# A change to a kernel

A Trainium2 kernel in raw Bass. Each change is traced through the code before it is run; then its result is given, and at the end why.

## The inputs

From the reference program:

~~~python
D_MODEL = 1024
BATCH = 1
SEQ = 2048
DEPTH = 2
EPS = 1e-6
S5_WIDTH = D_MODEL
S5_GROUP = 16
S5_GROUPS = S5_WIDTH // S5_GROUP
S5_STATE = 64
S5_CHUNK = 128
M_WIDTH = D_MODEL
M_HEADS = 4
M_HEAD_DIM = M_WIDTH // M_HEADS
M_CONV = 4
M_CHUNK = 128
A_HEAD_DIM = 64
A_HEADS = D_MODEL // A_HEAD_DIM
A_KV_HEADS = A_HEADS // 4
A_WINDOW = 128
ROPE_THETA = 500000.0
ROPE_DIM = A_HEAD_DIM // 4
EVEN_IN = 2 * S5_WIDTH + 2 * M_WIDTH
EVEN_OUT = S5_WIDTH + M_WIDTH
A_Q = A_HEADS * A_HEAD_DIM
A_KV = A_KV_HEADS * A_HEAD_DIM
ODD_IN = 2 * A_Q + 2 * A_KV
N_EVEN = (DEPTH + 1) // 2
N_ODD = DEPTH // 2
kernel_name = 'hybrid_s5_mlstm_swa_trunk'
F32 = jnp.float32
~~~

The reference program's inputs, by name, type and shape:

~~~text
x: float32 [1, 2048, 1024]
c: float32 [1, 1024]
positions: int32 [1, 2048]
ada_w: float32 [2, 1024, 3072]
ada_b: float32 [2, 3072]
norm_g: float32 [2, 1024]
ev_w_in: float32 [1, 1024, 4096]
s5_a_re: float32 [1, 64, 64]
s5_a_im: float32 [1, 64, 64]
s5_log_dt: float32 [1, 64]
s5_b_re: float32 [1, 64, 64, 16]
s5_b_im: float32 [1, 64, 64, 16]
s5_c_re: float32 [1, 64, 16, 64]
s5_c_im: float32 [1, 64, 16, 64]
s5_d: float32 [1, 1024]
s5_w_glu: float32 [1, 1024, 1024]
m_conv_w: float32 [1, 4, 1024]
m_conv_b: float32 [1, 1024]
m_wq: float32 [1, 4, 256, 256]
m_wk: float32 [1, 4, 256, 256]
m_wv: float32 [1, 4, 256, 256]
m_wo: float32 [1, 4, 256, 256]
m_w_if: float32 [1, 2048, 8]
m_b_if: float32 [1, 8]
m_norm_g: float32 [1, 4, 256]
m_skip: float32 [1, 1024]
ev_w_out: float32 [1, 2048, 1024]
od_w_in: float32 [1, 1024, 2560]
od_q_norm_g: float32 [1, 64]
od_k_norm_g: float32 [1, 64]
od_sinks: float32 [1, 16]
od_w_out: float32 [1, 1024, 1024]
~~~

## The kernel

This version passes the check below. Parts that the changes do not touch are left out, as marked.

~~~python
import math
from contextlib import ExitStack
import numpy as np
import concourse.bass as bass
from concourse import mybir
ALU = mybir.AluOpType
ACT = mybir.ActivationFunctionType
AX = mybir.AxisListType
F32 = mybir.dt.float32
F32R = mybir.dt.float32r
I32 = mybir.dt.int32
P = 128
D = 1024
KC = D // P
SEQ = 2048
TT = SEQ // P
NB = 4
BT = SEQ // NB
EPS = 1e-6
G = 64
GP = 16
NS = 64
CH = 8
NCH = SEQ // CH
KB = NCH // NB
MH = 4
HD = 256
MC = 128
NMC = SEQ // MC
AH = 16
AKV = 4
AD = 64
# ... lines 33 to 39 left out
ROWS = {}
# ... lines 41 to 43 left out
    ROWS[_name] = _at
# ... lines 45 to 47 left out
EBC, EBS, EAC, EAS, RAD = 640, 656, 672, 688, 704
# ... lines 49 to 73 left out
def exp_steps(nc, link, dst, x, n, r, whole):
    ts, stt = nc.vector.tensor_scalar, nc.vector.scalar_tensor_tensor
# ... lines 76 to 78 left out
    link(stt(out=r, in0=n, scalar=-0.693359375, in1=x, op0=ALU.mult, op1=ALU.add))
    link(stt(out=r, in0=n, scalar=0.693359375 - math.log(2.0), in1=r, op0=ALU.mult, op1=ALU.add))
# ... lines 81 to 85 left out
        link(stt(out=n, in0=n, scalar=1.0 / math.factorial(k), in1=r, op0=ALU.add, op1=ALU.mult))
    link(stt(out=dst, in0=n, scalar=1.0, in1=whole.bitcast(F32), op0=ALU.add, op1=ALU.mult))
class Core:
    pass
def names(nc, ctx):
# ... lines 91 to 93 left out
    def sem(name):
        m.sems.append(nc.alloc_semaphore(name=name))
# ... lines 96 to 104 left out
    m.u_d = dram("u_d", [D, NB, CH, KB])
    m.y_d = dram("y_d", [D, NB, CH, KB])
# ... lines 107 to 127 left out
    m.cols = ctx.enter_context(nc.sbuf_tensor("cols", [P, P], F32))
# ... lines 129 to 138 left out
class Tables:
    def __init__(self, m, ctx):
        self.size = 2 * G * (CH + 1) + 3 * G * CH + 4 * G * GP
        self.region = ctx.enter_context(m.nc.sbuf_tensor("s5_region", [P, self.size], F32))
        at = 0
# ... lines 144 to 153 left out
    tt = nc.vector.tensor_tensor
# ... lines 155 to 160 left out
def powers(nc, L, tab, tw, top):
    tt = nc.vector.tensor_tensor
    n = 1
    while n < top:
        wide = min(n, top - n)
        lo, hi = n + 1, n + 1 + wide
# ... lines 167 to 184 left out
def startup(m, a, t, xring):
    nc = m.nc
    with ExitStack() as ctx:
        sb = lambda n, s, d=F32: ctx.enter_context(nc.sbuf_tensor(n, s, d))
# ... lines 189 to 209 left out
        w_in = [m.sem(f"mod_w_in{k}") for k in range(KC)]
# ... lines 211 to 221 left out
        with nc.Block() as block:
            @block.sync
            def _(sp):
# ... lines 225 to 239 left out
                for k in range(KC // 2):
                    sp.dma_start(wr[k], wv[0, k]).then_inc(w_in[k], 16)
# ... lines 242 to 247 left out
                for k in range(KC // 2, KC):
                    sp.dma_start(wr[k], wv[0, k]).then_inc(w_in[k], 16)
# ... lines 250 to 254 left out
            def _(act):
# ... lines 256 to 260 left out
                nc.scalar.copy(m.cols[:], ps_v[:, 0:P]).then_inc(cols_ready, 1)
# ... lines 262 to 298 left out
            def _(pe):
# ... lines 300 to 319 left out
                for k in (0, 4):
                    for j in range(4):
                        pe.wait_ge(w_in[k + j], 16)
# ... lines 323 to 333 left out
            def _(v):
# ... lines 335 to 338 left out
                stt = nc.vector.scalar_tensor_tensor
# ... lines 340 to 416 left out
GQ = 4
def front(m, a, t, xring):
    nc = m.nc
    with ExitStack() as ctx:
        sb = lambda n, s, d=F32: ctx.enter_context(nc.sbuf_tensor(n, s, d))
# ... lines 422 to 440 left out
        w_in, w_hi, w_lo = m.sem("p1_w_in"), m.sem("p1_w_hi"), m.sem("p1_w_lo")
        g_done, g_read = m.sem("p1_done"), m.sem("p1_read")
# ... lines 443 to 454 left out
        with nc.Block() as block:
            @block.sync
            def _(sp):
                def weights(n):
                    if n:
                        sp.wait_ge(w_lo, n)
                    sp.dma_start(raw[:], w_cols[:, :, column(n):column(n) + P]).then_inc(w_in, 16)
# ... lines 462 to 494 left out
            def _(act):
# ... lines 496 to 513 left out
                def hi(n):
                    act.wait_ge(w_in, 16 * (n + 1))
                    if n >= 2:
                        act.wait_ge(g_done, unit(n - 2, NB - 1) + 1)
                    split_weights_hi(nc, act, raw, whl[n % 2]).then_inc(w_hi, 1)
                def out(n, b):
                    u = unit(n, b)
                    q = u % 2
                    act.wait_ge(g_done, u + 1)
# ... lines 523 to 557 left out
                for n in range(2, FRONT):
                    hi(n + 1)
# ... lines 560 to 567 left out
            def _(pool):
# ... lines 569 to 571 left out
                for i in range(G // GQ):
# ... lines 573 to 575 left out
                    v4 = lambda lo: pack[:, :, lo:lo + P].rearrange("p g (l q) -> p g l q", l=CH)
                    for lo, e, A, B in ((COC, qr, t.cx, t.cy), (COS, nq, t.cy, t.cx)):
                        pool_done.add(nc.gpsimd.tensor_tensor(tmq[0], x(e), c(A), ALU.mult))
                        done = pool_done.add(nc.gpsimd.tensor_tensor(tmq[1], x(qi), c(B), ALU.mult))
# ... lines 580 to 582 left out
                        nc.gpsimd.tensor_tensor(v4(lo), tmq[0], tmq[1], ALU.subtract).then_inc(out_mats, 1)
                        pool.wait_ge(out_mats, 2 * i + (1 if lo == COC else 2))
            @block.vector
            def _(v):
# ... lines 587 to 598 left out
                def parts(b, k):
# ... lines 600 to 604 left out
                    tt(m.hT[b][:, 1, k, :], f[e % 2], m.hT[b][:, 0, k, :].bitcast(F32), ALU.subtract).then_inc(split, 1)
                def lo(n):
                    v.wait_ge(w_hi, n + 1)
                    split_weights_lo(nc, raw, whl[n % 2]).then_inc(w_lo, 1)
                def circles(part):
                    eb = [small[:, :, 16 * j:16 * j + 16] for j in range(2)]
                    ea = [small[:, :, 32 + 16 * j:48 + 16 * j] for j in range(2)]
                    if part == 0:
# ... lines 613 to 628 left out
                        L(tt(ea[0][:, :, 1:2], w[0], w[1], ALU.subtract))
# ... lines 630 to 634 left out
                def natural(i):
                    g4 = slice(GQ * i, GQ * i + GQ)
                    back = lambda tab: tab[:, g4, CH - 1::-1].unsqueeze(3).broadcast_to([P, GQ, CH, GP])
                    ahead = lambda tab: tab[:, g4, 0:CH].unsqueeze(3).broadcast_to([P, GQ, CH, GP])
# ... lines 639 to 641 left out
                    for w, (o, A, B) in enumerate(((nx, t.btx, t.bty), (ny, t.bty, t.btx))):
# ... lines 643 to 646 left out
                        tt(o, *((o, tmp, ALU.subtract) if w else (tmp, o, ALU.add))).then_inc(nat_ready, 1)
                        v.wait_ge(nat_ready, 3 * i + 1 + w)
                    dve.add(tt(tmp, ahead(t.pw[0]), c(t.cx), ALU.mult))
                    if i:
                        v.wait_ge(k_done, i)
                    L(tt(kx, ahead(t.pw[1]), c(t.cy), ALU.mult))
                    tt(kx, tmp, kx, ALU.subtract).then_inc(nat_ready, 1)
                    v.wait_ge(nat_ready, 3 * i + 3)
                lo(0)
                for k in range(KC):
                    parts(0, k)
                lo(1)
# ... lines 659 to 665 left out
                lo(2)
                for n in range(2, FRONT):
                    lo(n + 1)
# ... lines 669 to 673 left out
            def _(pe):
# ... lines 675 to 683 left out
                def product(n, b, k):
# ... lines 685 to 695 left out
                    if k == KC - 1:
                        last.then_inc(g_done, 1)
# ... lines 698 to 731 left out
def split_weights_lo(nc, raw, w):
    return nc.vector.tensor_tensor(w[:, 1], raw[:], w[:, 0].bitcast(F32), ALU.subtract)
# ... lines 734 to 739 left out
def project2(m, a, t):
    nc = m.nc
    SL = 2 * NB
    LAST = SL * KC
    with ExitStack() as ctx:
        sb = lambda n, s, d=F32: ctx.enter_context(nc.sbuf_tensor(n, s, d))
# ... lines 746 to 750 left out
        at = [0]
        def cut(n):
            at[0] += n
            assert at[0] <= t.size
            return t.region[:, at[0] - n:at[0]]
# ... lines 756 to 767 left out
        py = ctx.enter_context(nc.psum_tensor("p2_y", [P, 2, NCH], F32))
        pgate = ctx.enter_context(nc.psum_tensor("p2_gate", [P, BT], F32))
        w_in, w_hi, w_lo = m.sem("p2_w_in"), m.sem("p2_w_hi"), m.sem("p2_w_lo")
        g_done, evac = m.sem("p2_done"), m.sem("p2_evacuated")
# ... lines 772 to 780 left out
        y_out = [m.sem(f"s5_y_out{j}") for j in range(2)]
        tab_ready, tab_free = m.sem("s5_tab_ready"), m.sem("s5_tab_free")
        table, step = Tally(m.sem("s5_table")), Tally(m.sem("p2_step"))
        w_cols = a["ev_w_in"][0].rearrange("(k p) n -> p k n", p=P)
        w2 = a["m_w_if"][0].rearrange("(h k p) n -> k p h n", h=2, p=P)
        section = lambda s: (s // 2) * P + (2 * D if s % 2 else D)
        SECS = 2 * KC
        def block_of(s):
            i, n = divmod(s, SL)
# ... lines 790 to 798 stand in the diff
                        sp.wait_ge(y_done, g - 3)
                    sp.dma_start(us[q].rearrange("r (b k) -> r b k", b=NB), u_rows(m.u_d, g)).then_inc(s5_in[q], 16)
                    sp.dma_start(wt[q][:], m.s5w_d[g]).then_inc(s5_in[q], 16)
                for g in range(3):
                    group(g)
                for s in range(LAST):
                    i, b, is_m, c = block_of(s)
                    if s % SL == 0:
                        if i >= 2:
                            sp.wait_ge(gate_done, i - 1)
                        sp.dma_start(wif[i % 2][:], w2[i]).then_inc(wif_in[i % 2], 16)
                    if b == 0 and s // NB + 1 < SECS:
                        if s:
                            sp.wait_ge(w_lo, s // NB)
                        at_col = section(s // NB + 1)
# ... lines 814 to 819 stand in the diff
                    i, b, is_m, c = block_of(s)
                    bank = pg[s % 4]
                    act.wait_ge(g_done, s + 1)
                    if is_m:
                        q = b
                        if i:
                            act.wait_ge(m_out[q], 16 * i)
# ... lines 827 to 833 left out
                        w0 = ROWS["conv_w"] + i
                        nc.scalar.activation(acc[c % 2], mb[q][:, 0:BT], ACT.Identity, scale=m.cols[:, w0:w0 + 1],
                                             bias=m.cols[:, ROWS["conv_b"] + i:ROWS["conv_b"] + i + 1]).then_inc(tapped, 1)
# ... lines 837 to 858 left out
                def y(g):
                    q = g % 2
                    act.wait_ge(y_done, g + 1)
                    if g >= 2:
                        act.wait_ge(y_out[q], 16 * (g // 2))
                    nc.scalar.copy(yo[q], py[:, q]).then_inc(y_read, 1)
                    act.wait_ge(y_read, g + 1)
                    act.dma_start(u_rows(m.y_d, g), yo[q].rearrange("r (b k) -> r b k", b=NB)).then_inc(y_out[q], 16)
                for s in range(LAST + 3):
                    if 1 <= s <= LAST:
                        evacuate(s - 1)
                    if s < LAST and s % NB == 2 and s // NB + 1 < SECS:
                        w = s // NB + 1
                        act.wait_ge(w_in, 16 * w)
                        if w >= 2:
                            act.wait_ge(g_done, NB * (w - 1))
                        split_weights_hi(nc, act, raw, whl[w % 2]).then_inc(w_hi, 1)
                    if 2 <= s < LAST + 2:
                        y(s - 2)
                    if 2 <= s < LAST + 2:
# ... lines 879 to 885 left out
                for j in range(2):
                    act.wait_ge(st_out[j], 16 * 2 * KC)
                    act.wait_ge(y_out[j], 16 * 4 * KC)
                act.wait_ge(gate_copied, NB)
            @block.gpsimd
            def _(pool):
                for g in range(LAST):
                    q, e = g % 4, g % 2
                    pool.wait_ge(s5_in[q], 32 * (g // 4 + 1))
                    hi = wt[q][:, EAC:EAC + 32].rearrange("p (a x) -> p a x", a=2).unsqueeze(3).broadcast_to([P, 2, 16, 16])
                    lo = lambda at_: wt[q][:, at_:at_ + 16].unsqueeze(1).unsqueeze(1).broadcast_to([P, 2, 16, 16])
                    v4 = lambda x: x.rearrange("p a (x y) -> p a x y", y=16)
                    table.add(nc.gpsimd.tensor_tensor(v4(pt), hi, lo(EBS), ALU.mult))
                    if g >= 2:
                        pool.wait_ge(z_ready, g - 1)
                    done = table.add(nc.gpsimd.tensor_tensor(v4(cs[e]), hi, lo(EBC), ALU.mult))
                    pool.wait_ge(table.sem, done)
                    nc.gpsimd.tensor_tensor(cs[e][:, 0], cs[e][:, 0], pt[:, 1], ALU.subtract).then_inc(tab_ready, 1)
# ... lines 904 to 906 left out
            def _(v):
                tt, stt = nc.vector.tensor_tensor, nc.vector.scalar_tensor_tensor
# ... lines 909 to 936 left out
                def taps(s):
# ... lines 938 to 942 left out
                    for j in range(1, 4):
                        w = ROWS["conv_w"] + KC * j + i
                        ins = stt(out=acc[c % 2], in0=cur[:, j:j + BT], scalar=m.cols[:, w:w + 1], in1=acc[c % 2],
# ... lines 946 to 950 left out
                for s in range(LAST + 3):
                    if s < LAST:
                        carry(s)
                        group(s)
                    if 1 <= s <= LAST:
                        taps(s - 1)
                    if s < LAST and s % NB == 2 and s // NB + 1 < SECS:
# ... lines 958 to 961 left out
            def _(pe):
                mm = nc.tensor.matmul
                def gemm(s):
# ... lines 965 to 970 left out
                    split_product(nc, pg[s % 4][:], lambda part, k: w[:, part, k, :], lambda part, k: x[:, part, k, :]).then_inc(g_done, 1)
# ... lines 972 to 994 left out
                for s in range(LAST + 2):
                    if s < LAST:
                        state(s)
                        gemm(s)
                    if s > SL and s % SL == 1:
                        gate(s // SL - 1)
                    if 1 <= s <= LAST:
                        y(s - 1)
def glu(m, a):
    nc = m.nc
    with ExitStack() as ctx:
# ... lines 1006 to 1012 stand in the diff
        ot = [sb(f"g_o{j}", [P, BT]) for j in range(2)]
        ps = [ctx.enter_context(nc.psum_tensor(f"g_ps{n}", [P, BT], F32)) for n in range(KC)]
        w_in = [m.sem(f"g_w_in{j}") for j in range(2)]
        w_hi, w_lo = m.sem("g_w_hi"), m.sem("g_w_lo")
        y_in, z_in = m.sem("g_y_in"), m.sem("g_z_in")
        y0_in = [m.sem(f"g_y0_in{p}") for p in range(KC // 2)]
        pre, gel, hi, lo = m.sem("g_pre"), m.sem("g_gelu"), m.sem("g_hi"), m.sem("g_lo")
        used, done, sig, gated, stored = m.sem("g_used"), m.sem("g_done"), m.sem("g_sigmoid"), m.sem("g_gated"), m.sem("g_final")
        out = [m.sem(f"g_out{j}") for j in range(2)]
        wv = a["s5_w_glu"][0].rearrange("(k p) n -> k p n", p=P)
        tiled = lambda d_: d_.rearrange("(k p) b j c -> b p k (j c)", p=P)
        yd = m.ys_d.rearrange("(b t) p k c -> k p b t c", b=NB)
# ... lines 1025 to 1031 stand in the diff
        def finish_block(act, b):
            if b + 1 < NB:
                for n in range(KC):
                    gelu(act, b + 1, n)
            for n in range(KC):
                act.wait_ge(done, b * KC + n + 1)
                if b:
                    act.wait_ge(gated, (b - 1) * KC + n + 1)
                nc.scalar.activation(sg[:, n], ps[n][:], ACT.Sigmoid).then_inc(sig, 1)
                if b == NB - 1 and n:
                    store(act, b, n - 1)
            for n in range(KC if b < NB - 1 else 0):
                store(act, b, n)
# ... lines 1045 to 1064 stand in the diff
                    parts(v, b + 1, k)
# ... lines 1066 to 1072 stand in the diff
                tt(ot[n % 2][:].rearrange("p (k j) -> p j k", j=CH), sg[:, n].rearrange("p (j k) -> p j k", j=CH),
                   zt[:, n].rearrange("p (j k) -> p j k", j=CH), ALU.mult).then_inc(stored, 1)
        with nc.Block() as block:
            @block.sync
            def _(sp):
                def y_and_u(b):
                    if b >= 2:
# ... lines 1080 to 1102 stand in the diff
                    if b + 1 < NB:
                        y_and_u(b + 1)
                    z(b)
                sp.wait_ge(w_lo, KC + 2)
                for j, name in enumerate(("m_wq", "m_wk", "m_wv", "m_wo")):
                    sp.dma_start(m.wide[:, 0:8 * HD].rearrange("p (k j e) -> p k j e", k=2, j=4)[:, :, j], a[name][0, 0].rearrange("(k p) e -> p k e", p=P)).then_inc(m.ahead, 16)
                for tile, d_ in zip(m.bridge, (m.xc_d, m.m_d)):
                    sp.dma_start(tile[:].rearrange("p (k t) -> p k t", k=2), d_[0:2 * P, 0:BT].rearrange("(k p) t -> p k t", p=P)).then_inc(m.ahead, 16)
                sp.wait_ge(pre, NB * KC)
                for k in range(4):
                    sp.dma_start(m.row[k], a["ev_w_out"][0, k * P:(k + 1) * P, :]).then_inc(m.ahead_w, 16)
# ... lines 1114 to 1120 stand in the diff
                    weights(k)
                for b in range(NB - 1):
                    finish_block(act, b)
# ... lines 1124 to 1130 stand in the diff
                    parts(v, 0, k)
                for b in range(NB - 1):
                    gate_block(v, b)
            @block.tensor
            def _(pe):
                def product(b, n, k):
                    w = lambda part: wg[:, part, k, n * P:(n + 1) * P]
                    nc.tensor.matmul(ps[n][:], w(0), gh[:, 0, k, :], start=(k == 0), stop=False)
                    nc.tensor.matmul(ps[n][:], w(0), gh[:, 1, k, :], start=False, stop=False)
                    return nc.tensor.matmul(ps[n][:], w(1), gh[:, 0, k, :], start=False, stop=(k == KC - 1))
                for b in range(NB - 1):
                    for k in range(KC):
                        if b == 0:
                            pe.wait_ge(w_lo, k + 3)
                        pe.wait_ge(lo, b * KC + k + 1)
# ... lines 1146 to 1153 left out
                for n in range(KC):
                    pe.wait_ge(sig, (NB - 2) * KC + n + 1)
                    for k in range(KC):
                        if n == 0:
                            pe.wait_ge(lo, (NB - 1) * KC + k + 1)
# ... lines 1159 to 1168 left out
class Gates:
    def __init__(self, m, a, ctx, bank):
        nc, self.m, self.a = m.nc, m, a
        R = self.R = MH * NMC
        sb = lambda n, s, d=F32: ctx.enter_context(nc.sbuf_tensor(n, s, d))
# ... lines 1174 to 1220 left out
    def vector(self, v, part):
# ... lines 1222 to 1224 left out
        tt, stt, ts = nc.vector.tensor_tensor, nc.vector.scalar_tensor_tensor, nc.vector.tensor_scalar
# ... lines 1226 to 1230 left out
        if part == 2:
            v.wait_ge(self.moved, 48)
            L(stt(out=w[0][:], in0=fr, scalar=-1.0, in1=fr, op0=ALU.mult, op1=ALU.min))
            exp_steps(nc, L, w[1][:], w[0][:], w[2][:], run[:], self.whole)
        if part == "2b":
# ... lines 1236 to 1240 left out
            for k in range(15, 1, -2):
                L(stt(out=w[2][:], in0=w[2][:], scalar=1.0 / k, in1=w[1][:], op0=ALU.add, op1=ALU.mult))
            L(stt(out=w[2][:], in0=w[2][:], scalar=1.0, in1=w[0][:], op0=ALU.add, op1=ALU.mult))
            L(ts(w[0][:], fr, 0.0, None, ALU.min))
            L(stt(out=w[0][:], in0=w[2][:], scalar=-2.0, in1=w[0][:], op0=ALU.mult, op1=ALU.add))
            L(nc.vector.memset(w[2][:], 1.0))
            L(nc.vector.tensor_tensor_scan(w[1][:], w[2][:], w[0][:], 0.0, ALU.mult, ALU.add))
            L(tt(q[:, 0, :], self.li, w[1][:], ALU.subtract))
# ... lines 1249 to 1255 left out
        if part == 6:
# ... lines 1257 to 1259 left out
            L(ts(q[:, 1, :], run[:], mcol[:, 0:1], -1.0, ALU.subtract, ALU.mult))
            L(ts(q[:, 2, :], q[:, 0, :], run[:, MC - 1:MC], None, ALU.subtract))
# ... lines 1262 to 1280 left out
def dense(m, a):
# ... lines 1282 to 1284 left out
    with ExitStack() as ctx:
        sb = lambda n, s, d=F32: ctx.enter_context(nc.sbuf_tensor(n, s, d))
        wo = sb("e_wout", [P, 2, KC, D], F32R)
        wo_raw = m.row
        wh = [sb(f"e_wh{j}", [P, 2, 2, 4, HD], F32R) for j in range(2)]
        wh_raw = m.wide[:, 0:8 * HD].rearrange("p (k j e) -> p k j e", k=2, j=4)
        x_raw, m_raw = (t[:].rearrange("p (k t) -> p k t", k=2) for t in m.bridge)
# ... lines 1292 to 1307 left out
        S = lambda names: (m.sem(f"e_{n}") for n in names.split())
        wh_in, wh_hi, wh_lo, x_in, u_hi, u_lo, u_done, g_done, g_read = S("wh_in wh_hi wh_lo x_in u_hi u_lo u_done g_done g_read")
# ... lines 1310 to 1312 left out
        wo_hi, wo_lo, y_in, y_hi, y_lo, t_done, gate_in, scaled, added = S("wo_hi wo_lo y_in y_hi y_lo t_done gate_in scaled added")
# ... lines 1314 to 1317 left out
        by_head = lambda d_: d_.rearrange("(h k p) (b t) -> h b p k t", k=2, p=P, b=NB)
# ... lines 1319 to 1321 left out
        with nc.Block() as block:
            @block.sync
            def _(sp):
# ... lines 1325 to 1333 left out
                def y(t):
                    if t:
                        sp.wait_ge(y_lo, t)
                    sp.dma_start(y_raw[:], m.ys_d[t]).then_inc(y_in, 16)
# ... lines 1338 to 1351 left out
                def next_inputs():
                    for j in range(4):
                        sp.wait_ge(st_out[j], 16 * 2 * (UNITS - NB + 1))
                    for tile, d_ in zip(m.row, (m.ck_d, m.cq_d)):
                        sp.dma_start(tile.rearrange("p (k t) -> p k t", k=KC), d_.rearrange("(k p) (c t) -> c p k t", p=P, t=MC)[0]).then_inc(m.ahead, 16)
                    sp.dma_start(m.gb[:], m.gb_d.rearrange("(h c) t -> c h t", h=MH)[0].partition_broadcast(P)).then_inc(m.ahead, 16)
                    sp.wait_ge(wh_lo, 2 * MH)
                    wide = m.wide[:].rearrange("p (h d) -> p h d", h=MH)
                    sp.dma_start(wide[:, :, 0:HD], m.vo_d[0][:, :, 0:HD]).then_inc(m.ahead, 16)
                    sp.dma_start(wide[:, :, HD + 1:], m.vo_d[0][:, :, HD:]).then_inc(m.ahead, 16)
# ... lines 1362 to 1389 left out
                for k in range(2):
                    sp.dma_start(m.bridge[k][:], next_wov[2 + k]).then_inc(m.ahead_w, 16)
# ... lines 1392 to 1397 left out
            def _(pool):
# ... lines 1399 to 1409 left out
                pool.wait_ge(m.ahead, 16 * 11)
                pool.wait_ge(causal_ready, 2)
                pool.wait_ge(gates.moved, 16)
                nc.gpsimd.tensor_tensor(m.pm0, m.causal[:].unsqueeze(1).broadcast_to([P, MH, MC]), m.gb[:], ALU.subtract).then_inc(masked, 1)
            @block.scalar
            def _(act):
                def head(h, j):
                    act.wait_ge(*((wh_in, 64 * h) if h else (m.ahead, 16 * 6)))
# ... lines 1418 to 1420 left out
                def unit(u):
                    act.wait_ge(*((x_in, 32 * u) if u else (m.ahead, 16 * 6)))
# ... lines 1423 to 1430 left out
                def y(t):
                    act.wait_ge(y_in, 16 * (t + 1))
# ... lines 1433 to 1440 left out
                def result(u, j):
# ... lines 1442 to 1444 left out
                    act.wait_ge(g_done, g + 1)
                    if g >= 4:
                        act.wait_ge(st_out[g % 4], 16 * (g // 4))
                    if j < 4:
                        if j < 2:
                            nc.scalar.activation(s, pg[g % 4][:], ACT.Copy, scale=HD ** -0.5).then_inc(g_read, 1)
# ... lines 1451 to 1454 left out
                    else:
                        s = stage[g % 4]
                        nc.scalar.activation(s[:, HD:2 * HD], pg[g % 4][:, HD:2 * HD], ACT.Sigmoid)
                        nc.scalar.copy(s[:, 0:HD], pg[g % 4][:, 0:HD]).then_inc(g_read, 1)
# ... lines 1459 to 1483 left out
            def _(v):
# ... lines 1485 to 1509 left out
                def residual(t):
# ... lines 1511 to 1517 left out
                    for n in range(2):
                        cols = slice(n * 512, (n + 1) * 512)
                        if t == LASTU:
                            v.wait_ge(t_done, t + 1 + n)
                        tt(up[:, cols], bank(t, n), gate[:, cols], ALU.mult).then_inc(scaled, 1)
                    for n in range(2):
                        cols = slice(n * 512, (n + 1) * 512)
                        v.wait_ge(scaled, 2 * t + n + 1)
                        tt(ht[t % 2][:, cols], ht[t % 2][:, cols], up[:, cols], ALU.add).then_inc(added, 1)
# ... lines 1527 to 1552 left out
            def _(pe):
# ... lines 1554 to 1558 left out
                def unit(u):
                    h = u // NB
                    w = wh[h % 2]
                    for j in range(8):
# ... lines 1563 to 1576 left out
                        last.then_inc(g_done, 1)
# ... lines 1578 to 1601 left out
def cell(m, a):
    nc = m.nc
    HW = HD + 1
    LAST = NMC - 1
    with ExitStack() as ctx:
        sb = lambda n, s, d=F32: ctx.enter_context(nc.sbuf_tensor(n, s, d))
# ... lines 1608 to 1634 left out
        S = lambda names: (m.sem(f"x_{n}") for n in names.split())
# ... lines 1636 to 1652 left out
        with nc.Block() as block:
            @block.sync
            def _(sp):
                def inputs(c):
# ... lines 1657 to 1668 left out
                    sp.dma_start(vo[j][:, :, 0:HD], m.vo_d[c][:, :, 0:HD]).then_inc(v_in[j], 16)
                    sp.dma_start(vo[j][:, :, HW:], m.vo_d[c][:, :, HD:]).then_inc(v_in[j], 16)
# ... lines 1671 to 1720 left out
            def _(pool):
                nc.gpsimd.memset(cst[:], 0.0).then_inc(made, 1)
                for j in range(2):
                    nc.gpsimd.memset(vo[j][:, :, HD:HW], 1.0).then_inc(made, 1)
                pool.wait_ge(made, 3)
                for c in range(1, NMC):
# ... lines 1727 to 1729 left out
                    nc.gpsimd.tensor_tensor(pm[c % 2][:], mask[:].unsqueeze(1).broadcast_to([P, MH, MC]), gb, ALU.subtract).then_inc(masked, 1)
            @block.scalar
            def _(act):
# ... lines 1733 to 1740 left out
                def first(c, h):
# ... lines 1742 to 1745 left out
                    nc.scalar.activation(kw[h % 2][:], KS[h % 2][:, 0:HD], ACT.Copy, scale=col(c, 2, h)).then_inc(kw_ready, 1)
# ... lines 1747 to 1750 left out
                def square(c, h):
                    act.wait_ge(hs_ready, seq(c, h) + 1)
                    nc.scalar.activation(ha[:, h, 0:HD], hs[c % 2][:, h], ACT.Square, accum_out=sm[c % 2][:, 2, h:h + 1]).then_inc(sq_ready, 1)
# ... lines 1754 to 1775 left out
                def norm(c):
# ... lines 1777 to 1781 left out
                    nc.scalar.activation(m.bridge[0][:], ht[c % 2], ACT.Square, accum_out=m.stat[:, 0, c // 4, c % 4:c % 4 + 1]).then_inc(h_squared, 1)
# ... lines 1783 to 1820 left out
            def _(v):
                def L(ins):
                    v.wait_ge(step.sem, step.add(ins))
                tt, stt, ts = nc.vector.tensor_tensor, nc.vector.scalar_tensor_tensor, nc.vector.tensor_scalar
                def weigh(c, h):
# ... lines 1826 to 1832 left out
                    tt(st[h % 2][:], KS[h % 2][:, HD:HD + MC], pm_of(c)[:, h, :], ALU.mult).then_inc(st_ready, 1)
                def state(c, h):
# ... lines 1835 to 1837 left out
                    stt(out=cst[:, h, 0], in0=cst[:, h, 0], scalar=d, in1=C0[:, 0:HW], op0=ALU.mult, op1=ALU.add).then_inc(c_ready, 1)
                    stt(out=cst[:, h, 1], in0=cst[:, h, 1], scalar=d, in1=C1[:, 0:HW], op0=ALU.mult, op1=ALU.add).then_inc(c_ready, 1)
                def output(c, h):
# ... lines 1841 to 1851 left out
                    if h == 0:
                        v.wait_ge(*((v_in[c % 2], 32 * ((c + 1) // 2)) if c else (m.ahead, 16 * 11)))
                        if c >= 2:
                            v.wait_ge(h_turned, 2 * c - 2)
                    stt(out=hs[c % 2][:, h], in0=ha[:, h, 0:HD], scalar=one(1), in1=vo[c % 2][:, h, HW:HW + HD], op0=ALU.mult, op1=ALU.mult).then_inc(hs_ready, 1)
                def variance(c):
                    v.wait_ge(sq_ready, seq(c, MH))
                    ts(sm[c % 2][:, 2], sm[c % 2][:, 2], 1.0 / HD, EPS, ALU.mult, ALU.add).then_inc(var_ready, 1)
# ... lines 1860 to 1883 left out
                def y_part(c):
                    v.wait_ge(y_hi, c + 1)
                    tt(yhl[:, 1], yf[:], yhl[:, 0].bitcast(F32), ALU.subtract).then_inc(y_lo, 1)
                def residual(c, n):
                    v.wait_ge(o_done, 2 * c + n + 1)
                    v.wait_ge(h_in[c % 2], 16 * (c // 2 + 1))
                    cols = ht[c % 2][:, n * 512:(n + 1) * 512]
                    tt(cols, cols, O[n][:], ALU.add).then_inc(added, 1)
                def out_weight(k):
                    v.wait_ge(wo_hi, k + 1)
                    tt(wo[:, 1, k, :], wo_raw[k % 4], wo[:, 0, k, :].bitcast(F32), ALU.subtract).then_inc(wo_lo, 1)
# ... lines 1895 to 1957 left out
            def _(pe):
                mm = nc.tensor.matmul
                def first(c, h):
                    i, j = seq(c, h), c % 2
                    if h == 0:
                        pe.wait_ge(*((c_in[j], 32 * ((c + 1) // 2)) if c else (m.ahead, 16 * 11)))
# ... lines 1964 to 1980 left out
                def second(c, h):
                    i, j = seq(c, h), c % 2
                    pe.wait_ge(kw_ready, i + 1)
                    if h == 0:
                        pe.wait_ge(*((v_in[j], 32 * ((c + 1) // 2)) if c else (m.ahead, 16 * 11)))
# ... lines 1986 to 2004 left out
                def outputs(c, n):
# ... lines 2006 to 2010 left out
                    cols = slice(n * 512, (n + 1) * 512)
# ... lines 2012 to 2053 left out
KINDS = ["z"] * 4 + ["k"] * 2 + ["q"] * 8 + ["v"] * 2 + ["z"] * 4
# ... lines 2055 to 2061 left out
def attend_in(m, a):
# ... lines 2063 to 2071 left out
    with ExitStack() as ctx:
        sb = lambda n, s, d=F32: ctx.enter_context(nc.sbuf_tensor(n, s, d))
# ... lines 2074 to 2101 left out
        S = lambda names: (m.sem(f"a_{n}") for n in names.split())
# ... lines 2103 to 2105 left out
        w_in, w_hi, w_lo, g_done, g_read = S("w_in w_hi w_lo g_done g_read")
# ... lines 2107 to 2125 left out
        with nc.Block() as block:
            @block.sync
            def _(sp):
                def weights(n):
                    if n:
                        sp.wait_ge(w_lo, n)
                    i = PART[n]
                    at = AH * AD + (AKV * AD if KINDS[n] == "v" else 0) + P * i
                    for x in range(2):
                        if KINDS[n] in "qz":
                            src = wq[i // 4 + (3 if KINDS[n] == "z" else 0), i % 4][:, :, x]
                        else:
                            src = wk[:, :, at + AD * x:at + AD * (x + 1)]
                        sp.dma_start(raw[:, :, AD * x:AD * (x + 1)], src).then_inc(w_in, 16)
# ... lines 2140 to 2189 left out
                sp.wait_ge(g_done, UNITS - 2)
# ... lines 2191 to 2197 left out
            def _(act):
# ... lines 2199 to 2208 left out
                def hi(n):
                    act.wait_ge(w_in, 32 * (n + 1))
                    if n >= 2:
                        act.wait_ge(g_done, unit[n - 2, NB - 1] + 1)
                    split_weights_hi(nc, act, raw, whl[n % 2]).then_inc(w_hi, 1)
                def out(n, b):
                    u, kind = unit[n, b], KINDS[n]
                    bank = pg[u % 4][:]
                    act.wait_ge(g_done, u + 1)
# ... lines 2218 to 2272 left out
                def out_weight(k):
                    act.wait_ge(o_gated, k + 1)
                    if k % 4 == 0:
                        act.wait_ge(g_done, unit[N - 1, k // 4] + 1)
# ... lines 2277 to 2302 left out
            def _(pool):
# ... lines 2304 to 2328 left out
                pool.wait_ge(g_done, UNITS - 2)
# ... lines 2330 to 2332 left out
            def _(v):
                def L(ins):
                    v.wait_ge(dve.sem, dve.add(ins))
                tt, ts, stt = nc.vector.tensor_tensor, nc.vector.tensor_scalar, nc.vector.scalar_tensor_tensor
# ... lines 2337 to 2345 left out
                def parts(b, k):
# ... lines 2347 to 2351 left out
                    tt(hT[b][:, 1, k, :], f[e % 2], hT[b][:, 0, k, :].bitcast(F32), ALU.subtract).then_inc(split, 1)
                def lo(n):
# ... lines 2354 to 2391 left out
                def scale_k(c):
# ... lines 2393 to 2395 left out
                    cols = m.kT[:, i, P + BT * b:P + BT * (b + 1)]
                    tt(cols, cols, pt[c % 2][:].rearrange("p a b -> p (a b)"), ALU.mult).then_inc(k_scaled, 1)
# ... lines 2398 to 2402 left out
                def part(k):
                    v.wait_ge(o_hi, k + 1)
                    tt(m.wout[:, k, 1, :], o_raw[k % 4], m.wout[:, k, 0, :].bitcast(F32), ALU.subtract).then_inc(o_lo, 1)
# ... lines 2406 to 2448 left out
            def _(pe):
# ... lines 2450 to 2459 left out
                def product(n, b, k):
# ... lines 2461 to 2471 left out
                    if k == KC - 1:
                        last.then_inc(g_done, 1)
# ... lines 2474 to 2524 left out
def attend(m, a, out):
    nc = m.nc
    STEPS = 4 * TT
    with ExitStack() as ctx:
        sb = lambda n, s, d=F32: ctx.enter_context(nc.sbuf_tensor(n, s, d))
# ... lines 2530 to 2545 left out
        S = lambda names: (m.sem(f"b_{n}") for n in names.split())
# ... lines 2547 to 2552 left out
        tiled = lambda d_: d_.rearrange("(i p) (t c) -> t p i c", p=P, c=P)
# ... lines 2554 to 2556 left out
        with nc.Block() as block:
            @block.sync
            def _(sp):
                def q_tile(t):
                    if t >= 3:
                        sp.wait_ge(s_done, 4 * (t - 2))
                    sp.dma_start(qt[t % 3], tiled(m.q_d)[t]).then_inc(q_in[t % 3], 16)
                def z_tile(t):
                    if t >= 3:
                        sp.wait_ge(y_ready, 4 * (t - 2))
                    sp.dma_start(zt[t % 3], tiled(m.z_d)[t]).then_inc(z_in[t % 3], 16)
# ... lines 2568 to 2627 left out
            def _(v):
# ... lines 2629 to 2631 left out
                def maxima(G):
# ... lines 2633 to 2647 left out
                    dve.add(tt(s[:, 3], sink[:, Q, :, x, :].rearrange("p a r -> p a r"), s[:, 0].rearrange("p (a r) -> p a r", a=2), ALU.subtract))
# ... lines 2649 to 2654 left out
                def y(G):
# ... lines 2656 to 2664 left out
                    tt(yhl[t % 2][:, 1, 2 * g:2 * g + 2, :], yf[G % 2][:], yhl[t % 2][:, 0, 2 * g:2 * g + 2, :].bitcast(F32),
                       ALU.subtract).then_inc(y_lo, 1)
                def output(c):
# ... lines 2668 to 2671 left out
                    cols = ht[t % 3][:, n * 512:(n + 1) * 512]
                    tt(cols, cols, po[n][:], ALU.add).then_inc(o_added, 1)
# ... lines 2674 to 2744 left out
_INS = ['x', 'c', 'positions', 'ada_w', 'ada_b', 'norm_g', 'ev_w_in', 's5_a_re', 's5_a_im', 's5_log_dt',
        's5_b_re', 's5_b_im', 's5_c_re', 's5_c_im', 's5_d', 's5_w_glu', 'm_conv_w', 'm_conv_b',
        'm_wq', 'm_wk', 'm_wv', 'm_wo', 'm_w_if', 'm_b_if', 'm_norm_g', 'm_skip', 'ev_w_out', 'od_w_in',
        'od_q_norm_g', 'od_k_norm_g', 'od_sinks', 'od_w_out']
def trunk(nc, a, out):
    with ExitStack() as ctx:
        m = names(nc, ctx)
        with ExitStack() as own:
            part = 2 * KC * BT
            at = nc.sbuf_base
            m.arena = own.enter_context(nc.sbuf_tensor("arena", [P, NB * part], F32))
            m.hT = [nc.alloc_sbuf_tensor_at(f"hT{b}", [P, 2, KC, BT], F32R, offset=at + 4 * b * part) for b in range(NB)]
            tables = Tables(m, own)
            xring = m.arena[:, KC * 3 * D:].rearrange("p (j d) -> p j d", d=D)
            startup(m, a, tables, xring)
# ... lines 2760 to 2772 stand in the diff
            m.clear()
            m.ada_sum = own.enter_context(nc.sbuf_tensor("ada_sum", [P, 3 * D // 2], F32))
            m.gate0 = own.enter_context(nc.sbuf_tensor("gate_row0", [P, D], F32))
            m.aw = own.enter_context(nc.sbuf_tensor("ada_w1", [P, 3 * D // 2], F32))
            m.gb = own.enter_context(nc.sbuf_tensor("gate_run", [P, MH, MC], F32))
            m.causal = own.enter_context(nc.sbuf_tensor("causal", [P, MC], F32))
            m.pm0 = m.spare[:, D:D + MH * MC].rearrange("p (h t) -> p h t", h=MH)
# ... lines 2780 to 2783 left out
        m.rq = ctx.enter_context(nc.sbuf_tensor("rq", [P, 4, P], F32))
        m.rinv = ctx.enter_context(nc.sbuf_tensor("rinv", [P, BT], F32))
        m.pick = ctx.enter_context(nc.sbuf_tensor("pick", [P, 32], F32))
        part = 2 * KC * BT
        m.gate = ctx.enter_context(nc.sbuf_tensor("gate_row", [P, D], F32))
        m.mask, m.mask0 = (ctx.enter_context(nc.sbuf_tensor(f"mask{j}", [P, 2 * P], F32)) for j in range(2))
        m.sink = ctx.enter_context(nc.sbuf_tensor("sinks", [P, 2, 2, 2, 2], F32))
        m.kT = ctx.enter_context(nc.sbuf_tensor("keys", [P, 2, P + SEQ], F32))
        m.shared_at = nc.sbuf_base
        m.shared = ctx.enter_context(nc.sbuf_tensor("shared", [P, NB * part], F32))
        m.wout = nc.alloc_sbuf_tensor_at("wout", [P, KC, 2, D], F32R, offset=m.shared_at)
        at = 2 * KC * D
        m.vv = m.shared[:, at:at + (TT + 1) * AKV * AD].rearrange("p (t c) -> p t c", c=AKV * AD)
        at += (TT + 1) * AKV * AD
        m.qt0, m.zt0 = (m.shared[:, at + j * D:at + (j + 1) * D].rearrange("p (i c) -> p i c", i=KC) for j in range(2))
        m.shared_used = at + 2 * D
# ... lines 2800 to 2814 left out
~~~

## The check

Each version is built for the chip and then run in the instruction-level simulator with its race detector on. The run must end, and the outputs must be finite and agree with the reference within bounds. A version can fail by a data race, a semaphore race, a deadlock, NaN or inf, wrong values, a read of memory that it has not written, or a refusal by the build. The simulator fills memory that was never written with NaN and refuses most reads of bytes that still belong to an earlier tile.

## Change 1, to the kernel above

~~~diff
--- before.py
+++ after.py
@@ -790,9 +790,18 @@
             return i, n % NB, n >= NB, i * NB + n % NB
         def u_rows(dram, g):
             return dram.rearrange("(g p) b j k -> g p b j k", p=GP)[g].rearrange("p b j k -> j p b k")
+        tiled = lambda d_: d_.rearrange("(k p) b j c -> b p k (j c)", p=P)[0]
         with nc.Block() as block:
             @block.sync
             def _(sp):
+                def next_stage():
+                    sp.wait_ge(g_done, LAST - NB + 1)
+                    for k in range(2):
+                        sp.dma_start(m.bridge[k][:], a["s5_w_glu"][0, k * P:(k + 1) * P, :]).then_inc(m.ahead_g, 16)
+                    sp.dma_start(m.four[:].rearrange("p (k t) -> p k t", k=KC), tiled(m.u_d)).then_inc(m.ahead_g, 16)
+                    for j in range(2):
+                        sp.wait_ge(y_out[j], 16 * 2 * KC)
+                    sp.dma_start(m.wide[:, 0:4 * BT].rearrange("p (k t) -> p k t", k=4), tiled(m.y_d)[:, 0:4]).then_inc(m.ahead_g, 16)
                 def group(g):
                     q = g % 4
                     if g >= 4:
@@ -814,6 +823,7 @@
                         sp.dma_start(raw[:], w_cols[:, :, at_col:at_col + P]).then_inc(w_in, 16)
                     if s + 3 < LAST:
                         group(s + 3)
+                next_stage()
             @block.scalar
             def _(act):
                 def evacuate(s):
@@ -1006,7 +1016,9 @@
         sb = lambda n, s, d=F32: ctx.enter_context(nc.sbuf_tensor(n, s, d))
         raw = [m.bridge[j] for j in range(2)]
         wg = sb("g_w", [P, 2, KC, D], F32R)
-        gt = [sb(f"g_g{j}", [P, KC, BT]) for j in range(2)]
+        gt_low = m.wide[:, 0:4 * BT].rearrange("p (k t) -> p k t", k=4)
+        gt_high, gt_odd = sb("g_g0", [P, 4, BT]), sb("g_g1", [P, KC, BT])
+        gt = lambda b, n: gt_odd[:, n] if b % 2 else gt_low[:, n] if n < 4 else gt_high[:, n - 4]
         ut, zt = m.four[:].rearrange("p (k t) -> p k t", k=KC), sb("g_z", [P, KC, BT])
         gh = sb("g_gh", [P, 2, KC, BT], F32R)
         sg = sb("g_s", [P, KC, BT])
@@ -1025,7 +1037,7 @@
         tt, stt = nc.vector.tensor_tensor, nc.vector.scalar_tensor_tensor
         def gelu(act, b, n):
             act.wait_ge(pre, b * KC + n + 1)
-            nc.scalar.activation(gt[b % 2][:, n], gt[b % 2][:, n], ACT.Gelu_apprx_tanh).then_inc(gel, 1)
+            nc.scalar.activation(gt(b, n), gt(b, n), ACT.Gelu_apprx_tanh).then_inc(gel, 1)
         def store(act, b, n):
             act.wait_ge(stored, b * KC + n + 1)
             act.dma_start(yd[n, :, b], ot[n % 2][:].rearrange("p (t c) -> p t c", c=P)).then_inc(out[n % 2], 16)
@@ -1045,20 +1057,20 @@
             if b == NB - 1:
                 store(act, b, KC - 1)
         def sum_(b, n):
-            stt(out=gt[b % 2][:, n], in0=ut[:, n], scalar=m.cols[:, ROWS["s5_d"] + n:ROWS["s5_d"] + n + 1],
-                in1=gt[b % 2][:, n], op0=ALU.mult, op1=ALU.add).then_inc(pre, 1)
+            stt(out=gt(b, n), in0=ut[:, n], scalar=m.cols[:, ROWS["s5_d"] + n:ROWS["s5_d"] + n + 1],
+                in1=gt(b, n), op0=ALU.mult, op1=ALU.add).then_inc(pre, 1)
         def parts(v, b, k):
             v.wait_ge(gel, b * KC + k + 1)
             if b and k < KC - 1:
                 v.wait_ge(used, (b - 1) * (KC - 1) + k + 1)
             elif b:
                 v.wait_ge(done, b * KC)
-            nc.vector.tensor_copy(gh[:, 0, k], gt[b % 2][:, k]).then_inc(hi, 1)
+            nc.vector.tensor_copy(gh[:, 0, k], gt(b, k)).then_inc(hi, 1)
             v.wait_ge(hi, b * KC + k + 1)
-            tt(gh[:, 1, k], gt[b % 2][:, k], gh[:, 0, k].bitcast(F32), ALU.subtract).then_inc(lo, 1)
+            tt(gh[:, 1, k], gt(b, k), gh[:, 0, k].bitcast(F32), ALU.subtract).then_inc(lo, 1)
         def gate_block(v, b):
             if b + 1 < NB:
-                v.wait_ge(y_in, 32 * (b + 1))
+                v.wait_ge(y_in, (32, 80, 112)[b])
                 for n in range(KC):
                     sum_(b + 1, n)
                 for k in range(KC):
@@ -1066,7 +1078,7 @@
             v.wait_ge(z_in, 16 * (b + 1))
             for n in range(KC):
                 v.wait_ge(sig, b * KC + n + 1)
-                tt(sg[:, n], sg[:, n], gt[b % 2][:, n], ALU.mult).then_inc(gated, 1)
+                tt(sg[:, n], sg[:, n], gt(b, n), ALU.mult).then_inc(gated, 1)
                 v.wait_ge(gated, b * KC + n + 1)
                 if b or n >= 2:
                     v.wait_ge(out[n % 2], 16 * ((b * KC + n) // 2))
@@ -1080,23 +1092,28 @@
                         sp.wait_ge(stored, (b - 1) * KC)
                     if b >= 1:
                         sp.wait_ge(pre, b * KC)
-                    sp.dma_start(gt[b % 2][:], tiled(m.y_d)[b]).then_inc(y_in, 16)
+                    if b % 2:
+                        sp.dma_start(gt_odd[:], tiled(m.y_d)[b]).then_inc(y_in, 16)
+                    else:
+                        sp.dma_start(gt_low, tiled(m.y_d)[b][:, 0:4]).then_inc(y_in, 16)
+                        sp.dma_start(gt_high[:], tiled(m.y_d)[b][:, 4:]).then_inc(y_in, 16)
                     sp.dma_start(ut, tiled(m.u_d)[b]).then_inc(y_in, 16)
                 def z(b):
                     if b >= 1:
                         sp.wait_ge(stored, b * KC)
                     sp.dma_start(zt[:], tiled(m.sz_d)[b]).then_inc(z_in, 16)
                 def first_pair(p):
-                    for tile, d_ in ((gt[0], m.y_d), (ut, m.u_d)):
-                        sp.dma_start(tile[:, 2 * p:2 * p + 2], tiled(d_)[0][:, 2 * p:2 * p + 2]).then_inc(y0_in[p], 16)
+                    sp.dma_start(gt_high[:, 2 * p - 4:2 * p - 2], tiled(m.y_d)[0][:, 2 * p:2 * p + 2]).then_inc(y0_in[p], 16)
                 def weights(k):
                     sp.wait_ge(w_lo, k + 1)
                     sp.dma_start(raw[k % 2][:], wv[k]).then_inc(w_in[k % 2], 16)
                 sp.sem_inc(w_lo, 2)
-                for p in range(KC // 2):
+                for k in range(2, 4):
+                    weights(k)
+                for p in range(2, KC // 2):
                     first_pair(p)
-                    weights(2 * p)
-                    weights(2 * p + 1)
+                for k in range(4, KC):
+                    weights(k)
                 y_and_u(1)
                 z(0)
                 for b in range(1, NB):
@@ -1114,7 +1131,7 @@
             @block.scalar
             def _(act):
                 def weights(k):
-                    act.wait_ge(w_in[k % 2], 16 * (k // 2 + 1))
+                    act.wait_ge(*((w_in[k % 2], 16 * (k // 2)) if k >= 2 else (m.ahead_g, 16 * 4)))
                     nc.scalar.copy(wg[:, 0, k, :], raw[k % 2][:]).then_inc(w_hi, 1)
                 for k in range(KC):
                     gelu(act, 0, k)
@@ -1124,7 +1141,7 @@
             @block.vector
             def _(v):
                 for k in range(KC):
-                    v.wait_ge(y0_in[k // 2], 32)
+                    v.wait_ge(*((y0_in[k // 2], 16) if k >= 4 else (m.ahead_g, 16 * 4)))
                     sum_(0, k)
                     v.wait_ge(w_hi, k + 1)
                     tt(wg[:, 1, k, :], raw[k % 2][:], wg[:, 0, k, :].bitcast(F32), ALU.subtract).then_inc(w_lo, 1)
@@ -2760,13 +2777,16 @@
             m.raw = own.enter_context(nc.sbuf_tensor("w_raw", [P, KC, P], F32))
             m.whl = [own.enter_context(nc.sbuf_tensor(f"w_hl{j}", [P, 2, KC, P], F32R)) for j in range(2)]
             front(m, a, tables, xring)
+            m.ahead_g = nc.alloc_semaphore(name="gate_ahead")
+            m.bridge = [nc.alloc_sbuf_tensor_at(f"bridge{j}", [P, D], F32, offset=at + 4 * j * D) for j in range(2)]
+            m.four = nc.alloc_sbuf_tensor_at("four", [P, 4 * D], F32, offset=at + 8 * D)
+            m.wide = nc.alloc_sbuf_tensor_at("wide", [P, MH * (2 * HD + 1)], F32, offset=at + 24 * D)
             project2(m, a, tables)
         m.clear()
         with ExitStack() as own:
             m.ahead = nc.alloc_semaphore(name="loaded_ahead")
-            m.bridge = [own.enter_context(nc.sbuf_tensor(f"bridge{j}", [P, D], F32)) for j in range(2)]
-            m.wide = own.enter_context(nc.sbuf_tensor("wide", [P, MH * (2 * HD + 1)], F32))
-            m.four = own.enter_context(nc.sbuf_tensor("four", [P, 4 * D], F32))
+            assert nc.sbuf_base == at
+            own.enter_context(nc.sbuf_tensor("lower", [P, 6 * D + MH * (2 * HD + 1)], F32))
             m.row = [m.four[:, j * D:(j + 1) * D] for j in range(4)]
             m.ahead_w = nc.alloc_semaphore(name="weights_ahead")
             glu(m, a)
~~~

### Trace

Step 1, hunks.
- `project2`, first hunk: adds `tiled` and `next_stage()`. These touch `m.bridge`, `m.four`, `m.wide`, `m.ahead_g`, and waits on `g_done` and `y_out`.
- Second hunk: SP calls `next_stage()` after its last loop.
- `glu`: block-even `gt` becomes `gt_low` (in `m.wide`) plus `gt_high`, and block-odd becomes `gt_odd`. `gelu`, `sum_`, `parts` and the gating multiply use `gt(b, n)`.
- `gate_block`: the `y_in` targets become 32, 80, 112.
- SP in `glu`: even blocks use two y DMAs. `first_pair` covers only y tiles 4 to 7, and `weights` starts at k=2.
- Act and vector: first waits go to `m.ahead_g`, 64.
- `trunk`: three tensors are placed over the arena, then "lower" reserves the same bytes.

Step 2, bytes. `part` = 2·8·512 = 8192 floats, so `hT[0]` is floats 0 to 8191 from `at`. Bridges take 0 to 2047. `four` at byte 8D takes 2048 to 6143. `wide` at byte 24D starts at 6144 and holds 4·513 = 2052 floats, ending at 8196. Does it spill into `hT[1]`? By four floats, but the prefetch writes only `m.wide[:, 0:4 * BT]`, which is 6144 to 8191. All four DMAs stay inside `hT[0]`.

Step 3, is `hT[0]` finished? `block_of(s)` gives b = s mod 4, with LAST = 64. The last b=0 product is s=60, and its last matmul makes `g_done` 61. The SP wait is `LAST - NB + 1` = 61. Matmuls complete in program order per the Trainium skill's TensorE page, so gemms 0, 4, ..., 60 are all past. The moving operand's name is in left-out lines; the printed `block_of` and the matching bound indicate `m.hT[b]`. The `gate` and `state` bodies are left out too. Their printed inputs are `wif`, `us` and `wt`, and nothing printed ties them to `hT`.

Step 4, y data. `u_rows` gives group g rows 16g to 16g+15. Tiles 0 to 3 are rows 0 to 511, groups 0 to 31. Each parity has 16 stores, 256 counts, and `16 * 2 * KC` = 256. Could increments of a later store fill the count? Before `yo[q]` is rewritten, act runs `act.wait_ge(y_out[q], 16 * (g // 2))`, so each semaphore has one DMA in flight. For g=32, q=0, it waits for 256 before issuing. Thus 256 means all sixteen landed, as the DMA page requires of a full increment. Tiles 4 to 7 are not fetched here. They are fetched in `glu`, after act's closing wait for 512.

Step 5, u data. `u_d` is complete before `project2`, whose `group(g)` already reads it, and nothing printed in `project2` writes it. The four view has 8·512 floats per partition on both sides. The weight slice is `[128, 1024]`, the same rows as `wv[0]` and `wv[1]`.

Step 6, can SP hang in `next_stage`? It stands after all of SP's own loads. The g=63 inputs are issued at s=60, and the last section's weights earlier, so PE reaches 61 and act reaches y(31) without further SP work.

Step 7, `ahead_g` across `m.clear()`. It comes from `nc.alloc_semaphore` directly, so it is not appended to `m.sems`. How `clear` walks that list is left out. If it cleared a contiguous range of numbers, `ahead_g`, allocated between the `front` and `project2` semaphores, would be hit. That stays a residual risk. Its total is two bridges, `four` and `wide`, 4·16 = 64, and both consumers wait for the full 64.

Step 8, reservation. The inner stack closes, returning the base to `at`, which the printed lines do not reassign before the assert. "lower" has 6·1024 + 2052 = 8196 floats, exactly covering the three tensors, so `glu` allocations land above the in-flight DMAs. The size equals the previous three tensors together. `glu` drops 2048 floats of `gt`, so space shrinks.

Step 9, first block of `glu`. SP adds 2 to `w_lo`. `weights(2)` waits for 3, meaning the low part of k=0 is done and `raw[0]` is free; `weights(3)` waits for 4. Act waits for `w_in[k % 2]` at `16 * (k // 2)`: k=2 16, k=3 16, k=4 32, k=7 48. Issued per parity are k=2,4,6 or 3,5,7, three each, which agrees. `weights(4)` waits for `w_lo` 5, after k=2 was consumed, so increments do not mix.

Step 10, y tiles. p=2 writes `gt_high[:, 0:2]` from tiles 4:6, and p=3 writes 2:4 from 6:8. Vector at k=4,5 waits for `y0_in[2]` 16, at k=6,7 for `y0_in[3]`, one DMA each. `gt(0,4)` is `gt_high[:, 0]`, so the indices match. For k≥4 `ut` was covered by the earlier wait for 64. Cycle check: first pairs come behind `weights(3)`, which needs only `w_lo` 4, i.e. vector k=1. Vector k=1 needs only prefetched data. There is no cycle.

Step 11, `y_in`. Block 1: odd y plus `ut`, 32. Block 2: low, high, `ut`, 48 more, 80. Block 3: 112. Can later DMAs satisfy an earlier target? Block 2 is issued after `pre` 16, which follows vector's wait for 32. Block 3 is issued after `pre` 24, which follows 80. Each target is reached only by its own full set. Reuse of the even buffer waits for `stored` 8, and reuse of the odd one for 16.

Step 12, the new alias meets an old prefetch. SP later writes `m_wq` and the others over `m.wide[:, 0:8 * HD]`, the same 2048 floats as `gt_low`, with only `sp.wait_ge(w_lo, KC + 2)` directly in front. Is block 2 still reading `gt_low`? Ahead of it on SP, the loop ends with z(3), whose `sp.wait_ge(stored, b * KC)` is 24. `stored` 24 is the last multiply of block 2. Vector issues each such multiply after waiting for `gated`, whose instruction reads `gt(2, n)`. The `parts(2, k)` reads pass through `lo`, PE, `done` and `sig` before `gated`. Block 3 uses `gt_odd`. The overwrite is ordered.

Step 13, the other prefetches. The bridge refill waits for `w_lo` 10, all eight low parts, as its raw tiles need. `m.row` over `ut` waits for `pre` 32, the last `sum_`. Both remain sufficient. The last block's gating calls are not in the printed lines; for b=3 the tuple is guarded by `if b + 1 < NB`.

Step 14, legality. The vector and act operands are `[P, 512]` float32 slices in SBUF, each from partition 0, like before. DMA destinations have partition as dim 0 and contiguous rows, from SP without cast.

Step 15, weighing. No printed line yields a fault. The riskiest access is the `m_wq` load over `gt_low`, closed by z(3)'s wait for `stored` 24. Next is the prefetch over `hT[0]`, closed by `g_done` 61. The unseen body of `m.clear()` and the unseen readers of the arena leave some doubt. The forecast is a pass.

Verdict before the run: it passes the check (chance of passing: 85 in 100).

### Result

The version passed the check. It also gave the right result on a Trainium2 chip.

## Why change 1 passed

A near version read memory that it had not written, or went out of bounds:

~~~text
RuntimeError: Attempt to read data for sbuf tensor four (id: 65) accessed memory that's potentially conflicting with
  - ahead_u_4383 (line 793, 
~~~

From that version to this one:

~~~diff
--- before.py
+++ after.py
@@ -791,6 +791,4 @@
         def u_rows(dram, g):
             return dram.rearrange("(g p) b j k -> g p b j k", p=GP)[g].rearrange("p b j k -> j p b k")
-        ahead = [nc.alloc_sbuf_tensor_at(f"ahead_{n}", [P, KC, BT] if n == "u" else [P, 4, BT] if n == "y" else [P, D], F32, offset=m.next_at + o)
-                 for n, o in (("w0", 0), ("w1", 4 * D), ("u", 8 * D), ("y", 24 * D))]
         tiled = lambda d_: d_.rearrange("(k p) b j c -> b p k (j c)", p=P)[0]
         with nc.Block() as block:
@@ -800,9 +798,9 @@
                     sp.wait_ge(g_done, LAST - NB + 1)
                     for k in range(2):
-                        sp.dma_start(ahead[k][:], a["s5_w_glu"][0, k * P:(k + 1) * P, :]).then_inc(m.ahead_g, 16)
-                    sp.dma_start(ahead[2][:], tiled(m.u_d)).then_inc(m.ahead_g, 16)
+                        sp.dma_start(m.bridge[k][:], a["s5_w_glu"][0, k * P:(k + 1) * P, :]).then_inc(m.ahead_g, 16)
+                    sp.dma_start(m.four[:].rearrange("p (k t) -> p k t", k=KC), tiled(m.u_d)).then_inc(m.ahead_g, 16)
                     for j in range(2):
                         sp.wait_ge(y_out[j], 16 * 2 * KC)
-                    sp.dma_start(ahead[3][:], tiled(m.y_d)[:, 0:4]).then_inc(m.ahead_g, 16)
+                    sp.dma_start(m.wide[:, 0:4 * BT].rearrange("p (k t) -> p k t", k=4), tiled(m.y_d)[:, 0:4]).then_inc(m.ahead_g, 16)
                 def group(g):
                     q = g % 4
@@ -2781,13 +2779,13 @@
             front(m, a, tables, xring)
             m.ahead_g = nc.alloc_semaphore(name="gate_ahead")
-            m.next_at = at
+            m.bridge = [nc.alloc_sbuf_tensor_at(f"bridge{j}", [P, D], F32, offset=at + 4 * j * D) for j in range(2)]
+            m.four = nc.alloc_sbuf_tensor_at("four", [P, 4 * D], F32, offset=at + 8 * D)
+            m.wide = nc.alloc_sbuf_tensor_at("wide", [P, MH * (2 * HD + 1)], F32, offset=at + 24 * D)
             project2(m, a, tables)
         m.clear()
         with ExitStack() as own:
             m.ahead = nc.alloc_semaphore(name="loaded_ahead")
-            assert nc.sbuf_base == m.next_at
-            m.bridge = [own.enter_context(nc.sbuf_tensor(f"bridge{j}", [P, D], F32)) for j in range(2)]
-            m.four = own.enter_context(nc.sbuf_tensor("four", [P, 4 * D], F32))
-            m.wide = own.enter_context(nc.sbuf_tensor("wide", [P, MH * (2 * HD + 1)], F32))
+            assert nc.sbuf_base == at
+            own.enter_context(nc.sbuf_tensor("lower", [P, 6 * D + MH * (2 * HD + 1)], F32))
             m.row = [m.four[:, j * D:(j + 1) * D] for j in range(4)]
             m.ahead_w = nc.alloc_semaphore(name="weights_ahead")
~~~

Most easily broken was the identity of the prefetched bytes. In `project2`, SP writes `m.four[:]`, `m.bridge[k][:]` and `m.wide[:, 0:4 * BT]`. In `glu`, `ut`, `raw` and `gt_low` are views of those same tensors, created by `alloc_sbuf_tensor_at` before `project2`. "lower" only reserves their 8196 floats per partition, and no printed line reads or writes it.

The near version wrote through `ahead_u`, at offset 8D bytes, then made `four` as a new tensor there (two bridges of 4D bytes come first). The addresses agree, yet the message reports a read of `four` as conflicting with `ahead_u_4383`. The deciding rule comes from the message: the simulator refuses most reads of bytes that still belong to another tensor. Using one tensor on both sides removes that. By the printed addresses the near version would read the intended bytes on a chip, likely harmless there; not run.

Ordering, from the code, also holds. The `g_done` wait of 61 follows gemm 60, the last with b = 0. `y_out` at 256 per parity covers groups 0 to 31. Both readers wait for `ahead_g` at 64, four DMAs of 16. The later weights load over `gt_low` follows z(3)'s wait for `stored` at 24.

The trace in hindsight. The forecast was right. Steps 3, 4, 11 and 12 decided the ordering: 61, 256, the targets 32, 80 and 112, and 24 all recount correctly. One count is off: steps 1 and 8 speak of three tensors, but the diff places four (`bridge0`, `bridge1`, `four` and `wide`); the total of 8196 floats already includes both bridges, so no conclusion changes. The gap is in step 8: it matched 8196 floats and the addresses but never asked under which tensor name the bytes were written and read, the one point on which the near version failed. Step 3 rested on the left-out operand of `gemm`, and step 7 on the left-out body of `m.clear()`. The passing run settles both doubts for this program: the early overwrite of `hT[0]` harmed nothing, and `ahead_g` still served the waits for 64.

To carry over. When a load is moved ahead of the stage that allocates its buffer, check both that earlier readers of those bytes have finished and that the load and its later readers use the same tensor, since this simulator refuses most reads of bytes that still belong to another tensor.
